# A change to a kernel

A Trainium2 kernel in raw Bass. Each change is traced through the code before it is run; then its result is given, and at the end why.

## The inputs

From the reference program:

~~~python
D_MODEL = 1024
BATCH = 1
SEQ = 256
DEPTH = 2
POOL_WINDOWS = (2, 4, 8, 16)
POOL_GROUP = 128
POOL_WIDTH = POOL_GROUP * len(POOL_WINDOWS)
ATTN_HEADS = 8
HEAD_DIM = 64
ATTN_WIDTH = ATTN_HEADS * HEAD_DIM
MOBA_BLOCK = 256
MOBA_TOPK = 3
Q_CHUNK = 64
RNN_BLOCKS = 10
RNN_BLOCK = 128
RNN_WIDTH = RNN_BLOCKS * RNN_BLOCK
RNN_CONV = 4
RG_C = 8.0
D_FF = 2816
FFN_CONV = 3
EPS = 1e-6
NEG_INF = -1e30
N_EVEN = (DEPTH + 1) // 2
N_ODD = DEPTH // 2
N_MIXERS = 2
N_SSD_LAYERS = (DEPTH + N_MIXERS - 1) // N_MIXERS
N_MLA_LAYERS = DEPTH // N_MIXERS
N_SUBLAYERS = 3
FFN_RES_WEIGHT = 0.5
NORM_EPS = 1e-6
SSD_EXPAND = 2
D_INNER = SSD_EXPAND * D_MODEL
SSD_HEAD_DIM = 64
SSD_HEADS = D_INNER // SSD_HEAD_DIM
SSD_GROUPS = 8
SSD_HEADS_PER_GROUP = SSD_HEADS // SSD_GROUPS
SSD_STATE = 128
SSD_CONV = 5
SSD_CHUNK = 128
SSD_CONV_CH = D_INNER + 2 * SSD_GROUPS * SSD_STATE
SSD_IN = D_INNER + SSD_CONV_CH + 2 * SSD_HEADS
SSD_NORM_GROUP = D_INNER // SSD_GROUPS
MLA_HEADS = 16
def setup_inputs(seed=0):
    out = dict(first_inputs(seed))
    for name, value in second_inputs(seed + 1).items():
        if name != "x":
            out[name + "_2"] = value
    return out
def setup_inputs(seed=0):
    import zlib
    import numpy as np
    out = dict(_drawn_inputs(seed))
    spreads = {}
    factors = {'pa_q_gain': 4.872,
     'pa_k_gain': 5.288,
     'rg_conv_b': 2.82,
     'rg_b_a': 8.0,
     'rg_b_x': 8.0,
     'ffn_conv_b': 4.939,
     'ssd_conv_b_2': 7.462,
     'ssd_d_2': 8.0,
     'ssd_norm_g_2': 3.054,
     'mla_q_norm_g_2': 8.0,
     'mla_kv_norm_g_2': 7.453,
     'mla_q_head_g_2': 8.0,
     'mla_k_head_g_2': 8.0}
    for name, (base, spread) in spreads.items():
        noise = np.random.default_rng([zlib.crc32(name.encode()), seed]).standard_normal(out[name].shape)
        drawn = base * np.exp(spread * noise) if base else spread * noise
        out[name] = jnp.asarray(drawn.astype(out[name].dtype))
    for name, factor in factors.items():
        out[name] = (out[name] * factor).astype(out[name].dtype)
    return out
~~~

## The kernel

This version passes the check below. Parts that the changes do not touch are left out, as marked.

~~~python
from contextlib import ExitStack
import numpy as np
import concourse.bass as bass
from concourse import mybir
F32 = mybir.dt.float32
F32R = mybir.dt.float32r
I32 = mybir.dt.int32
BF16 = mybir.dt.bfloat16
ALU = mybir.AluOpType
ACT = mybir.ActivationFunctionType
AX = mybir.AxisListType
P = 128
T = 256
D = 1024
KD = D // P
# ... lines 16 to 21 left out
RNN = 10
# ... lines 23 to 30 left out
STAGES = [("pa_in", 8), ("pa_out", 4), ("f0_up", 22), ("f0_down", 11),
          ("rg_in", 10), ("rg_out", 5), ("f1_up", 22), ("f1_down", 11),
          ("g00_up", 22), ("g00_down", 11), ("ssd_in", 25), ("ssd_out", 8),
          ("g01_up", 22), ("g01_down", 11), ("g10_up", 22), ("g10_down", 11),
          ("mla_in", 3), ("mla_uq", 4), ("mla_ukv", 2), ("mla_out", 4),
          ("g11_up", 22), ("g11_down", 11)]
# ... lines 37 to 41 left out
SLABS = dict(STAGES)
UPS = ["pa_in", "f0_up", "rg_in", "f1_up", "g00_up", "ssd_in", "g01_up", "g10_up",
       "mla_in", "g11_up"]
EV0, OD0, _e, _o = {}, {}, 0, 0
for _name in UPS:
    EV0[_name], OD0[_name] = _e, _o
    _e += (SLABS[_name] + 1) // 2
    _o += SLABS[_name] // 2
RESID, SUMS, HID, _h = {}, {}, {}, 0
for _name, _s in STAGES:
    if _name.endswith(("down", "out")):
# ... lines 53 to 73 left out
for _name, _s in [("ident", 128), ("ones", 128), ("pair64", 128),
# ... lines 75 to 77 left out
    _c += _s
NCON = _c
TWO_PI = float(2 * np.pi)
ROUND = float(3 << 22)
_t1 = 6.28125
_t2 = float(np.float32(np.round((2 * np.pi - _t1) * 2 ** 22) / 2 ** 22))
TURN = (_t1, _t2, float(np.float32(2 * np.pi - _t1 - _t2)))
DOWN = {"f0_up": "f0_down", "f1_up": "f1_down", "g00_up": "g00_down", "g01_up": "g01_down",
        "g10_up": "g10_down", "g11_up": "g11_down"}
MODS_PER = {"f0_down": 2, "f1_down": 2, "g00_up": 2, "g00_down": 2, "g01_up": 2, "g01_down": 2,
            "g10_up": 2, "g10_down": 2}
def units_after():
# ... lines 90 to 96 stand in the diff
            counts[n] = done
    for n in range(1, NSLABS):
        counts[n] = max(counts[n], counts[n - 1])
    return counts
class Steps:
    def __init__(self, eng, sem):
# ... lines 103 to 109 left out
    def link(self, ins):
        self.wait(self.put(ins))
# ... lines 112 to 118 left out
def build(nc, x, slabs, par, con, tab, small, cvec, pos, wmod, out):
    with ExitStack() as ctx:
# ... lines 121 to 129 left out
        X = sb("X", [P, KD, T])
        XH = sb("XH", [P, KD, T], F32R)
        XL = sb("XL", [P, KD, T], F32R)
# ... lines 133 to 138 left out
        S = sb("S", [P, 4096])
        PAR = sb("PAR", [P, NPAR])
        CN = sb("CN", [P, NCON])
        modw = sb("modw", [P, MODW, D])
        cond = sb("cond", [P, D])
        posi = sb("posi", [P, T], I32)
        MOD = sb("MOD", [P, 2 * 72])
        MG = sb("MG", [P, 2 * 24])
        GT = sb("GT", [P, 2 * 24])
        R = sb("R", [P, 2 * T])
        c4 = sb("c4", [P, 4 * RNN])
        tiny = sb("tiny", [P, 256])
# ... lines 151 to 169 left out
        VT1 = A1[:, 10:14, :].rearrange("p (k a) t -> p k (a t)", k=2)
        VT2 = A2[:, 0:8, :].rearrange("p (k a) t -> p k (a t)", k=2)
        KPS, KR = A2[:, 8, :], A2[:, 9, :]
        PAD = 16
        UP = over("UP", [P, 3, 4, PAD + T], F32, hh_at)
        VRAW = over("VRAW", [P, 4, T], F32, hl_at)
# ... lines 176 to 183 stand in the diff
            pooled pool_mixed cat_hi scores_ready shift_ready exp_ready prob_ready
            turn_ready turned_ready head_ready head_kept ri_ready it_ready ix_ready rg_exp
            rg_arg rg_root silu_ready dt_z dt_u dt_log exponents_ready xs_turn xs_turned
            col_turn cols_ready cb_ready expo_ready decay_ready mt_ready y_ready yz_ready
            ysq_ready ysum_ready ysum_kept yroot_ready ydiag_ready yspread_ready yn_ready
            yh_ready decay_made lat_kept lat_sum lat_root lat_hi pe_scaled rope_summed
# ... lines 190 to 203 left out
        ident, ones = con_mat("ident"), con_mat("ones")
# ... lines 205 to 207 left out
        def _(sp):
            sp.dma_start(X[:], x).then_inc(q["par_loaded"], 16)
            sp.dma_start(CN[:], con).then_inc(q["par_loaded"], 16)
            sp.dma_start(PAR[:], par).then_inc(q["par_loaded"], 16)
            def load(k, n, i=None):
                sp.wait_ge(q["lo_ready"], plus(2 * (n - RAW + 1), i, 2 * RAW))
                src = slabs[n] if i is None else slabs[i * RAW + n]
                sp.dma_start(raw[:, k, :], src).then_inc(raw_loaded[k], 16)
            for n in range(RAW):
                sp.dma_start(raw[:, n, :], slabs[n]).then_inc(raw_loaded[n], 16)
# ... lines 218 to 228 left out
            for k in range(4):
                sp.wait_ge(q["resid_ready"], RESID["g11_down"] + 2 * k + 2)
                sp.dma_start(out[:, 2 * k:2 * k + 2, :], X[:, 2 * k:2 * k + 2, :]).then_inc(q["out_stored"], 16)
            sp.wait_ge(q["out_stored"], 64)
        @block.tensor
        def _(pe):
            mm = nc.tensor.matmul
            def three(dst, n, j, xh, xl, start):
                k = n % SPLIT
                wh, wl = hi[:, k, j * P:(j + 1) * P], lo[:, k, j * P:(j + 1) * P]
                mm(dst, wh, xh, start=start, stop=False, skip_group_check=True)
                mm(dst, wh, xl, start=False, stop=False, skip_group_check=True)
                return mm(dst, wl, xh, start=False, stop=False, skip_group_check=True)
            def up_slab(stage, s, i=None):
# ... lines 243 to 246 left out
                for m in range(2):
                    pe.wait_ge(q["lo_ready"], plus(2 * n + m + 1, i, 8))
                    for kt in range(KD):
                        last = three(bank[n % 4][:, m * T:(m + 1) * T], n, m * KD + kt,
                                     XH[:, kt, :], XL[:, kt, :], start=(m == 0 and kt == 0))
                last.then_inc(q["slab_used"], 1)
            def first_up_slab(stage, preps):
                n = N0[stage]
                pe.wait_ge(q["lo_ready"], 2 * n + 2)
                for kt in range(KD):
                    pe.wait_ge(q["x_ready"], KD * (preps - 1) + kt + 1)
                    for m in range(2):
                        last = three(bank[n % 4][:, m * T:(m + 1) * T], n, m * KD + kt,
                                     XH[:, kt, :], XL[:, kt, :], start=(m == 0 and kt == 0))
                last.then_inc(q["slab_used"], 1)
            def up_stage(stage, preps, between=None):
                loops = SLABS[stage] // 4 - 1 if SLABS[stage] >= 16 and between is None else 0
                first_up_slab(stage, preps)
                for s in range(1, 4 if loops else SLABS[stage]):
# ... lines 266 to 268 left out
                if loops:
# ... lines 270 to 272 left out
                    for s in range(4 + 4 * loops, SLABS[stage]):
                        up_slab(stage, s)
            def down_slab(stage, s, i=None):
                n = N0[stage] + s
                pe.wait_ge(q["h_ready"], plus(HID[stage] + s + 1, i, 4))
                for kk in range(2):
                    pe.wait_ge(q["lo_ready"], plus(2 * n + kk + 1, i, 8))
                    for m in range(KD):
# ... lines 281 to 285 left out
                        last = three(bank[4 + m // 2][:, m % 2 * T:(m % 2 + 1) * T], n, kk * KD + m,
                                     xh, xl, start=False)
                return last.then_inc(q["slab_used"], 1)
            def down_stage(stage, before=None):
                pe.wait_ge(q["h_ready"], HID[stage] + 1)
                for b in range(4, 8):
                    mm(bank[b][:, 0:2], zero[:, :], zero[:, 0:2], start=True, stop=False,
                       skip_group_check=True)
                loops = SLABS[stage] // 4 if SLABS[stage] > 8 else 0
                if loops:
                    with pe.Fori(0, loops) as i:
                        for s in range(4):
                            down_slab(stage, s, i)
                for s in range(4 * loops, SLABS[stage] - 1):
                    if before is not None:
                        before(s)
                    down_slab(stage, s)
                s = SLABS[stage] - 1
                n = N0[stage] + s
                pe.wait_ge(q["h_ready"], HID[stage] + s + 1)
                pe.wait_ge(q["lo_ready"], 2 * n + 2)
                for m in range(KD):
                    for kk in range(2):
                        last = three(bank[4 + m // 2][:, m % 2 * T:(m % 2 + 1) * T], n, kk * KD + m,
                                     HH[:, 2 * s + kk, :], HL[:, 2 * s + kk, :], start=False)
                    if m % 2 and m < KD - 1:
                        last.then_inc(q["pair_summed"], 1)
                last.then_inc(q["slab_used"], 1)
            norms = [0]
# ... lines 315 to 331 stand in the diff
                        pe.wait_ge(q["exp_ready"], done + h - 1)
                    for j in range(2):
                        last = mm(bank[h % 2][:, j * T:(j + 1) * T], query(h, j), key(h),
                                  start=(j == 0), stop=(j == 1), skip_group_check=True)
                    last.then_inc(q["scores_ready"], 1)
                def turn(h):
# ... lines 338 to 340 left out
                    for k in range(2):
                        for j in range(2):
                            at = (h % 2) * 512 + j * T + k * P
                            last = nc.tensor.transpose(bank[2 + h % 2][:, k * T + j * P:k * T + (j + 1) * P],
                                                       S[:, at:at + P], ident)
                    last.then_inc(q["turn_ready"], 1)
                def output(h):
                    pe.wait_ge(q["turned_ready"], done + h + 1)
                    pair, row = h // 2, h % 2 * 64
                    if row == 0 and pair >= 2:
                        pe.wait_ge(q["head_kept"], pairs + pair - 1)
                    for k in range(2):
                        at = 1024 + (h % 2) * 512 + k * T
                        last = mm(bank[4 + pair % 2][row:row + 64, 0:T], value(h, k),
                                  S[:, at:at + T], start=(k == 0), stop=(k == 1), skip_group_check=True)
# ... lines 356 to 368 left out
            def qk_sum(s):
                pe.wait_ge(q["qk_squares"], s - 1)
                mm(bank[2 + s][:, :], con_mat("pair64"), S[:, (s - 2) * 512:(s - 1) * 512],
# ... lines 372 to 375 left out
            for j in range(2):
                for v in range(4):
                    last = nc.tensor.transpose(bank[2 + j][:, v * P:(v + 1) * P],
                                               VRAW[:, v, j * P:(j + 1) * P], ident)
# ... lines 380 to 387 left out
            for g in range(4):
                last = mm(bank[6 + g // 2][:, g % 2 * T:(g % 2 + 1) * T], SW[:, g, :],
                          UP[:, 0, g, PAD:PAD + T], start=(g % 2 == 0), stop=(g % 2 == 1),
                          skip_group_check=True)
# ... lines 392 to 395 left out
            down_stage("f0_down")
            norm()
            def gates(s):
# ... lines 399 to 402 left out
                mm(bank[4 + s % 2][:, 0:T], SW[:, 4 + s, :], S[:, at:at + T], start=True, stop=False,
                   skip_group_check=True)
                mm(bank[4 + s % 2][:, T:2 * T], SW[:, 14 + s, :], S[:, at:at + T], start=False,
                   stop=True, skip_group_check=True).then_inc(q["ri_ready"], 1)
# ... lines 407 to 472 left out
            for h in range(SSD_H):
# ... lines 474 to 477 left out
                pair, row = h // 2, h % 2 * 64
                if row == 0 and pair >= 2:
                    pe.wait_ge(q["yz_ready"], pair - 1)
# ... lines 481 to 488 left out
            def spread(g):
# ... lines 490 to 492 left out
                mm(bank[g % 4][:, 0:T], ones, A2[:, g, :], start=True, stop=True).then_inc(q["yspread_ready"], 1)
# ... lines 494 to 519 left out
            pe.wait_ge(q["x_ready"], 88)
# ... lines 521 to 554 left out
            def mk_spread(u):
# ... lines 556 to 558 left out
                mm(bank[6 + u % 2][:, :], ones, S[:, 2048 + u % 2 * 512:2560 + u % 2 * 512], start=True,
                   stop=True).then_inc(q["mk_spread"], 1)
            for s in range(2):
                n = N0["mla_ukv"] + s
                for m in range(8):
# ... lines 564 to 570 left out
                    for kt in range(2):
                        last = three(bank[m // 2][:, m % 2 * T:(m % 2 + 1) * T], n, 2 * m + kt,
                                     XH[:, 3 + kt, :], XL[:, 3 + kt, :], start=(m % 2 == 0 and kt == 0))
# ... lines 574 to 580 left out
            for r in range(4):
                j, half = r % 2, r // 2
                for v in range(8):
                    last = nc.tensor.transpose(bank[r][:, v * 64:(v + 1) * 64],
                                               A1[64:P, 8 * half + v, j * P:(j + 1) * P],
                                               CN[64:P, CON["ident"] + 64:CON["ident"] + P])
# ... lines 587 to 598 left out
            down_stage("g11_down")
        @block.scalar
        def _(act):
# ... lines 602 to 611 left out
            def down_stage(stage, between={}):
                loops = SLABS[stage] // 4 if SLABS[stage] > 8 and not between else 0
                if loops:
                    with act.Fori(0, loops) as i:
                        for s in range(4):
                            split_hi(N0[stage] + s + 2, i)
                for s in range(4 * loops, SLABS[stage] - 1):
                    split_hi(N0[stage] + s + 2)
                    if s in between:
                        between[s]()
            norms = [0]
            def norm(stage, layer=0, shift=None, bank_of_sums=3, then=None):
                k = norms[0]
                norms[0] += 1
                f(tiny[:, 61:62], tiny[:, 60:61], ACT.Sqrt)
                for m, w in ((0, 2), (2, 2), (4, 2), (6, 1), (7, 1)):
                    if k:
                        act.wait_ge(q["resid_ready"], 8 * (k - 1) + m + w)
                    f(S[:, m * T:(m + w) * T], X[:, m:m + w, :].rearrange("p a t -> p (a t)"),
                      ACT.Square).then_inc(q["squares_ready"], w)
# ... lines 632 to 639 stand in the diff
                    if shift is None:
                        f(XH[:, kt, :], S[:, kt * T:(kt + 1) * T], ACT.Copy).then_inc(q["xh_ready"], 1)
                    else:
                        f(XH[:, kt, :], S[:, kt * T:(kt + 1) * T], ACT.Identity,
                          bias=MOD[:, 72 * layer + shift + kt:72 * layer + shift + kt + 1]).then_inc(q["xh_ready"], 1)
                if then is not None:
                    f(tiny[:, 61:62], tiny[:, 60:61], then)
            def conv_ffn(stage, layer):
                def pair(p, i=None):
                    b = p % 2
                    for side in range(2):
# ... lines 651 to 653 left out
                        if side == 0 and p >= 2:
                            act.wait_ge(q["h_ready"], plus(HID[DOWN[stage]] + p - 1, i, 2))
                        for m in range(2):
                            k = 2 * p + m + 22 * side
                            last = f(S[:, b * 1024 + side * 512 + m * T:b * 1024 + side * 512 + (m + 1) * T],
                                     bank[n % 4][:, m * T:(m + 1) * T], ACT.Identity,
                                     scale=col(f"fconv{layer}", 88 + k, i, 4),
                                     bias=col(f"fconvb{layer}", k, i, 4))
                        last.then_inc(q["lin_ready"], 1)
                    e, v = up_count(stage, 2 * p + 1)
                    act.wait_ge(e, plus(v, i, 2))
                    f(S[:, 2048 + b * 512:2560 + b * 512], S[:, b * 1024 + 512:b * 1024 + 1024],
                      ACT.Gelu_apprx_tanh).then_inc(q["gelu_ready"], 1)
                pair(0)
                pair(1)
                with act.Fori(0, 4) as i:
                    pair(2, i)
                    pair(3, i)
                pair(10)
            def gated_ffn(stage):
                def pair(p, i=None):
# ... lines 675 to 678 left out
                    if p >= 2:
                        act.wait_ge(q["h_ready"], plus(HID[DOWN[stage]] + p - 1, i, 2))
# ... lines 681 to 683 left out
                pair(0)
                pair(1)
                with act.Fori(0, 4) as i:
                    pair(2, i)
                    pair(3, i)
                pair(10)
            def attention(done, heads, scale, scores, cat, pairs):
                def exps(h):
# ... lines 692 to 694 left out
                    for j in range(2):
                        at = h % 2 * 512 + j * T
                        last = f(S[:, at:at + T], scores(h, j), ACT.Exp, scale=scale(h, j),
                                 bias=tiny[:, h % 2 * 8 + 2 + j:h % 2 * 8 + 3 + j],
# ... lines 699 to 726 left out
            for s in range(8):
# ... lines 728 to 740 left out
                if 3 <= s <= 6:
                    at = 2048 + (s - 3) * 512
                    act.wait_ge(q["qk_var"], s - 2)
                    f(S[:, at:at + 512], S[:, at:at + 512], ACT.Sqrt).then_inc(q["qk_norm"], 1)
# ... lines 745 to 752 left out
            for g in range(4):
                last = f(CAT1[:, g, :], bank[6 + g // 2][:, g % 2 * T:(g % 2 + 1) * T], ACT.Copy,
                         scale=col("pool_scale", g))
# ... lines 756 to 763 left out
            def softplus_1():
                f(tiny[:, 20:30], col_span("lam", 10), ACT.Abs).then_inc(q["act_steps"], 1)
                act.wait_ge(q["act_steps"], 2)
                f(tiny[:, 20:30], tiny[:, 20:30], ACT.Exp, scale=-1.0).then_inc(q["decay_z"], 1)
# ... lines 768 to 773 left out
            def gate_tanhs(s):
                act.wait_ge(q["ri_ready"], s + 1)
                f(A1[:, s, :], bank[4 + s % 2][:, 0:T], ACT.Tanh, scale=0.5,
                  bias=c4[:, 2 * RNN + s:2 * RNN + s + 1])
                f(S[:, 512 + s % 2 * T:512 + (s % 2 + 1) * T], bank[4 + s % 2][:, T:2 * T], ACT.Tanh,
                  scale=0.5, bias=c4[:, 3 * RNN + s:3 * RNN + s + 1]).then_inc(q["it_ready"], 1)
            act.wait_ge(q["c4_ready"], 1)
            for s in range(RNN):
# ... lines 782 to 787 left out
                f(S[:, s % 2 * T:(s % 2 + 1) * T], bank[n % 4][:, T:2 * T], ACT.Identity,
                  scale=col("rconv", 30 + s), bias=col("rconvb", s)).then_inc(q["lin_ready"], 1)
# ... lines 790 to 793 left out
            for s in range(RNN):
                at = 1024 + s * T
                f(S[:, at:at + T], A1[:, s, :], ACT.Tanh, scale=c4[:, s:s + 1],
                  bias=c4[:, s:s + 1]).then_inc(q["act_steps"], 1)
                act.wait_ge(q["act_steps"], 2 + RNN + s + 1)
                f(A1[:, s, :], A1[:, s, :], ACT.Exp, scale=c4[:, RNN + s:RNN + s + 1],
                  bias=c4[:, RNN + s:RNN + s + 1]).then_inc(q["rg_exp"], 1)
            for s in range(RNN):
                at = 1024 + s * T
                act.wait_ge(q["rg_arg"], s + 1)
                f(S[:, at:at + T], S[:, at:at + T], ACT.Sqrt).then_inc(q["rg_root"], 1)
# ... lines 805 to 823 left out
            for s in range(25):
# ... lines 825 to 827 left out
                if s < 16:
                    if s >= 2:
                        act.wait_ge(q["silu_ready"], s - 1)
                    for m in range(2):
                        last = f(S[:, s % 2 * 512 + m * T:s % 2 * 512 + (m + 1) * T],
                                 bank[n % 4][:, m * T:(m + 1) * T], ACT.Identity,
                                 scale=col("sconv", 64 + 2 * s + m), bias=col("sconvb", 2 * s + m))
                    last.then_inc(q["lin_ready"], 1)
                    if s:
                        ssd_silu(s - 1)
                elif s == 16:
                    ssd_silu(15)
                    f(S[0:64, 2048:2304], bank[n % 4][0:64, 0:T], ACT.Identity,
                      bias=PAR[0:64, COL["dt_bias"]:COL["dt_bias"] + 1]).then_inc(evacuated[0], 1)
# ... lines 842 to 844 left out
                if s == 17:
# ... lines 846 to 848 left out
                    f(S[0:64, 2304:2560], S[0:64, 2304:2560], ACT.Exp, scale=-1.0).then_inc(q["dt_z"], 1)
# ... lines 850 to 857 left out
            for h in range(SSD_H):
# ... lines 859 to 865 left out
                f(E[:, 2:6:3, :], bank[b + 1][:, T:2 * T].rearrange("p (a t) -> p a t", a=2), ACT.Exp,
                  bias=cols[:, 3, 32 + h:33 + h]).then_inc(q["decay_made"], 1)
                act.wait_ge(q["decay_made"], h + 1)
                f(E[:, 1, :], E[:, 1, :], ACT.Copy, scale=cols[:, 0, h:h + 1])
                f(E[:, 2, :], E[:, 2, :], ACT.Copy, scale=cols[:, 1, 32 + h:33 + h]).then_inc(q["decay_ready"], 1)
# ... lines 871 to 875 left out
            f(tiny[:, 80:96], tiny[:, 64:80], ACT.Sqrt, scale=1.0 / 256, bias=tiny[:, 59:60]).then_inc(q["yroot_ready"], 1)
# ... lines 877 to 910 left out
            f(tiny[:, 118:120], bank[4][:, 2:4], ACT.Sqrt, scale=1.0 / 256, bias=tiny[:, 59:60])
            f(R[64:P, 0:T], bank[5][64:P, 0:T], ACT.Sqrt, scale=1.0 / 256,
              bias=tiny[64:P, 59:60]).then_inc(q["lat_root"], 1)
            for u in range(8):
# ... lines 915 to 925 left out
                f(S[:, 1024 + u % 2 * 512:1536 + u % 2 * 512], src[:, :], ACT.Copy,
                  scale=col("mqh")).then_inc(q["mq_kept"], 1)
            act.wait_ge(q["mq_var"], 1)
            f(tiny[:, 160:192], tiny[:, 128:160], ACT.Sqrt, bias=tiny[:, 59:60]).then_inc(q["mq_root"], 1)
            act.wait_ge(q["mq_ready"], 8)
            for u in range(8):
# ... lines 932 to 939 left out
                f(KH[0:64, 2 * u:2 * u + 2, :], src[0:64, :].rearrange("p (a t) -> p a t", a=2), ACT.Copy,
                  scale=PAR[0:64, COL["mkh"]:COL["mkh"] + 1])
                f(A1[64:P, 2 * u:2 * u + 2, :], src[64:P, :].rearrange("p (a t) -> p a t", a=2),
                  ACT.Copy).then_inc(q["mk_kept"], 1)
                if u % 4 == 3:
                    s = u // 4
                    act.wait_ge(q["mk_var"], s + 1)
                    f(tiny[:, 224 + 16 * s:240 + 16 * s], tiny[:, 192 + 16 * s:208 + 16 * s], ACT.Sqrt,
                      bias=tiny[:, 59:60]).then_inc(q["mk_root"], 1)
# ... lines 949 to 959 left out
            down_stage("g11_down")
        @block.vector
        def _(dve):
            v = nc.vector
            step = Steps(dve, q["vec_steps"])
            stt = v.scalar_tensor_tensor
# ... lines 966 to 975 left out
            def down_stage(stage, between={}, mods=0):
                loops = SLABS[stage] // 4 if SLABS[stage] > 8 and not between and not mods else 0
                if loops:
                    with dve.Fori(0, loops) as i:
                        for s in range(4):
                            split_lo(N0[stage] + s + 2, i)
                for s in range(4 * loops, SLABS[stage] - 2):
# ... lines 983 to 1004 stand in the diff
                            dve.wait_ge(q["pair_summed"], 3 * SUMS[stage] // 4 + k + 1)
                        else:
                            dve.wait_ge(q["slab_used"], N0[stage] + SLABS[stage])
                    else:
                        n = N0[stage] + k
                        b = n % 4
                        if k < 3:
                            split_lo(n + 2, halves=(0, 1) if k < 2 else (0,))
                        dve.wait_ge(q["slab_used"], n + 1)
                    if gate is None and k < 3:
                        v.tensor_tensor(X[:, 2 * k:2 * k + 2, :], two(bank[b][:, :]), X[:, 2 * k:2 * k + 2, :],
                                        ALU.add).then_inc(q["resid_ready"], 2)
                    elif gate is None:
                        for m in (6, 7):
                            v.tensor_tensor(X[:, m, :], bank[b][:, m % 2 * T:(m % 2 + 1) * T], X[:, m, :],
                                            ALU.add).then_inc(q["resid_ready"], 1)
                    else:
                        for m in (2 * k, 2 * k + 1):
                            stt(out=X[:, m, :], in0=bank[b][:, m % 2 * T:(m % 2 + 1) * T],
                                scalar=GT[:, gate + m:gate + m + 1], in1=X[:, m, :],
                                op0=ALU.mult, op1=ALU.add).then_inc(q["resid_ready"], 1)
                split_lo(following, halves=(1,))
            norms = [0]
# ... lines 1028 to 1039 stand in the diff
                    if shift is None:
                        last = v.tensor_tensor(XL[:, kt, :], S[:, kt * T:(kt + 1) * T], high, ALU.subtract)
                    else:
                        last = stt(out=XL[:, kt, :], in0=S[:, kt * T:(kt + 1) * T],
                                   scalar=MOD[:, shift + kt:shift + kt + 1], in1=high,
                                   op0=ALU.add, op1=ALU.subtract)
# ... lines 1046 to 1052 stand in the diff
                rest(KD - 2)
                rest(KD - 1)
                split_lo(N0[stage] + 1)
            units = [0]
            def modulation(count):
                for n in range(units[0], min(units[0] + count, MODS)):
                    w = modw[:, n % MODW, :]
                    dve.wait_ge(mod_loaded[n % MODW], 16 * (n // MODW + 1))
                    if n == 0:
                        dve.wait_ge(q["cond_ready"], 1)
                    v.tensor_tensor_reduce(out=w, in0=w, in1=cond[:, :], scale=1.0, scalar=0.0, op0=ALU.mult,
                                           op1=ALU.add, accum_out=MOD[:, n:n + 1]).then_inc(q["mod_used"], 1)
                    if n % 24 == 23:
                        modulation_ready(n // 24)
                units[0] = min(units[0] + count, MODS)
            def modulation_ready(g):
                M, at = MOD[:, 24 * g:24 * g + 24], 8 * g
                dve.wait_ge(q["mod_used"], 24 * g + 24)
                step.link(v.tensor_tensor(M, M, col_span("bmod", 24, 24 * g), ALU.add))
                stt(out=MG[:, at:at + 8], in0=M[:, 8:16], scalar=1.0, in1=col_span("ng", 8, at),
                    op0=ALU.add, op1=ALU.mult)
                v.tensor_scalar(GT[:, at:at + 8], M[:, 16:24], 1.0 if g % 3 == 1 else 0.5, None,
                                ALU.mult).then_inc(q["mod_ready"], 1)
            def hidden(buf, stage, p, i=None, made=None):
# ... lines 1077 to 1081 left out
                v.tensor_tensor(hl, two(buf), hh.bitcast(F32), ALU.subtract).then_inc(q["h_ready"], 1)
            def conv_ffn(stage, layer, gelus):
                def pair(p, i=None):
                    b = p % 2
                    for side in range(2):
                        n = N0[stage] + 2 * p + side
                        split_lo(n + 2, i)
                        dve.wait_ge(q["lin_ready"], plus(LIN[stage] + 2 * p + side + 1, i, 4))
                        marks = []
                        for tap in (1, 2):
                            for m in range(2):
# ... lines 1093 to 1097 left out
                                last = stt(out=z, in0=bank[n % 4][:, m * T:(m + 1) * T - tap],
                                           scalar=col(f"fconv{layer}", (2 - tap) * 44 + k, i, 4), in1=z,
                                           op0=ALU.mult, op1=ALU.add)
# ... lines 1101 to 1103 left out
                    dve.wait_ge(q["gelu_ready"], plus(gelus + p + 1, i, 2))
# ... lines 1105 to 1109 left out
                pair(0)
                pair(1)
                with dve.Fori(0, 4) as i:
                    step.enter(i, 12)
                    pair(2, i)
                    pair(3, i)
                    step.leave(4)
                pair(10)
            def gated_ffn(stage, mods=0):
                def gated_pair(p, i=None):
# ... lines 1120 to 1136 left out
                    v.tensor_tensor(hl, two(buf), hh.bitcast(F32), ALU.subtract).then_inc(q["h_ready"], 1)
                if mods:
                    for p in range(11):
                        gated_pair(p)
                        modulation(mods)
# ... lines 1142 to 1150 left out
            def attention(done, heads, scale=None, slopes=None):
                def maxima(h):
# ... lines 1153 to 1155 left out
                    else:
# ... lines 1157 to 1159 left out
                        step.link(stt(out=buf, in0=DIST, scalar=slopes[h] / scale, in1=bank[h % 2][:, :],
                                      op0=ALU.mult, op1=ALU.add))
                        s = two(buf)
                    t = tiny[:, h % 2 * 8:h % 2 * 8 + 8]
                    step.link(v.tensor_reduce(t[:, 0:2], s, AX.X, ALU.max))
                    if scale is None:
                        stt(out=t[:, 2:4], in0=t[:, 0:2], scalar=-1.0, in1=tiny[:, 160 + 2 * h:162 + 2 * h],
                            op0=ALU.mult, op1=ALU.mult).then_inc(q["shift_ready"], 1)
                    else:
                        v.tensor_scalar(t[:, 2:4], t[:, 0:2], -scale, None, ALU.mult).then_inc(q["shift_ready"], 1)
                maxima(0)
                for h in range(heads):
# ... lines 1172 to 1175 left out
                    step.link(v.reciprocal(t[:, 6:8], t[:, 4:6]))
# ... lines 1177 to 1182 left out
            def cat_lo(cat):
                for k in range(4):
                    dve.wait_ge(q["cat_hi"], 4 * cats[0] + k + 1)
                    v.tensor_tensor(XL[:, 2 * k:2 * k + 2, :], cat[:, 2 * k:2 * k + 2, :],
                                    XH[:, 2 * k:2 * k + 2, :].bitcast(F32), ALU.subtract).then_inc(q["x_ready"], 2)
                cats[0] += 1
            def log1p_rest(z, u, lg, tmp, y, out_):
                step.link(v.tensor_scalar(tmp, u, 1.0, None, ALU.is_equal))
                step.link(stt(out=u, in0=u, scalar=-1.0, in1=tmp, op0=ALU.add, op1=ALU.add))
                step.link(v.reciprocal(u, u))
                step.link(v.tensor_tensor(lg, lg, u, ALU.mult))
                step.link(v.tensor_tensor(lg, lg, tmp, ALU.add))
                step.link(v.tensor_tensor(lg, lg, z, ALU.mult))
                return stt(out=out_, in0=y, scalar=0.0, in1=lg, op0=ALU.max, op1=ALU.add)
            v.memset(tiny[:, 60:61], 1.0)
            v.memset(tiny[:, 59:60], EPS)
            v.memset(zero[:, :], 0.0).then_inc(q["zero_ready"], 1)
            dve.wait_ge(q["par_loaded"], 48)
# ... lines 1201 to 1207 stand in the diff
                at = 2048 + (s - 2) * 512
                dve.wait_ge(q["qk_norm"], s - 1)
                stt(out=A1[:, 2 * (s - 2):2 * (s - 1), :], in0=two(bank[s][:, :] if s < 4 else bank[s - 4][:, :]),
                    scalar=col("q_gain" if s < 4 else "k_gain"), in1=two(S[:, at:at + 512]),
                    op0=ALU.mult, op1=ALU.mult).then_inc(evacuated[s % 2], 1)
            for s in range(8):
                split_lo(s + 2)
                if 3 <= s <= 6:
                    dve.wait_ge(q["qk_sum"], s - 2)
                    at = 2048 + (s - 3) * 512
                    step.link(v.tensor_scalar(S[:, at:at + 512], bank[1 + s][:, :], 1.0 / HD1, EPS,
                                              ALU.mult, ALU.add))
                    v.reciprocal(S[:, at:at + 512], S[:, at:at + 512]).then_inc(q["qk_var"], 1)
# ... lines 1221 to 1224 left out
            residual("pa_out")
# ... lines 1226 to 1228 left out
            def softplus_1():
                dve.wait_ge(q["decay_z"], 2)
                v.tensor_scalar(u, z, 1.0, None, ALU.add).then_inc(q["decay_u"], 1)
# ... lines 1232 to 1239 left out
            down_stage("f0_down", {3: softplus_1, 4: softplus_2}, mods=MODS_PER["f0_down"])
            residual("f0_down")
            norm("rg_in", "nmix1")
            def gated_input(s):
                t = S[:, 512 + s % 2 * T:512 + (s % 2 + 1) * T]
                dve.wait_ge(q["it_ready"], s + 1)
                step.link(v.tensor_scalar(t, t, 0.5, 0.5, ALU.mult, ALU.add))
                v.tensor_tensor(IX[:, s, :], t, S[:, s % 2 * T:(s % 2 + 1) * T], ALU.mult).then_inc(q["ix_ready"], 1)
            for s in range(RNN):
                n = N0["rg_in"] + s
                split_lo(n + 2)
                dve.wait_ge(q["lin_ready"], LIN["rg_in"] + s + 1)
                for tap in (1, 2, 3):
                    zt = S[:, s % 2 * T + tap:(s % 2 + 1) * T]
                    last = stt(out=zt, in0=bank[n % 4][:, T:2 * T - tap], scalar=col("rconv", (3 - tap) * 10 + s),
                               in1=zt, op0=ALU.mult, op1=ALU.add)
# ... lines 1256 to 1261 left out
            for s in range(RNN):
# ... lines 1263 to 1265 left out
                stt(out=th, in0=sq, scalar=1.0, in1=th, op0=ALU.add, op1=ALU.mult).then_inc(q["rg_arg"], 1)
            dve.wait_ge(q["ix_ready"], RNN)
            for s in range(RNN):
# ... lines 1269 to 1271 left out
                step.link(v.tensor_tensor_scan(IX[:, s, :], a, th, 0.0, ALU.mult, ALU.add))
# ... lines 1273 to 1275 left out
                if s % 2:
                    last.then_inc(q["h_ready"], 1)
            down_stage("rg_out")
            residual("rg_out")
# ... lines 1280 to 1303 left out
            for s in range(25):
                n = N0["ssd_in"] + s
                split_lo(n + 2)
                if s < 16:
                    dve.wait_ge(q["lin_ready"], LIN["ssd_in"] + s + 1)
# ... lines 1309 to 1329 left out
                if s == 17:
                    dve.wait_ge(q["dt_z"], 1)
                    v.tensor_scalar(S[0:64, 2560:2816], S[0:64, 2304:2560], 1.0, None,
                                    ALU.add).then_inc(q["dt_u"], 1)
                if s == 20:
# ... lines 1335 to 1340 left out
                    v.tensor_tensor_scan(z2[0:32, :], u2[0:32, :], t2[0:32, :], 0.0, ALU.mult, ALU.add)
                    step.link(v.tensor_tensor_scan(z2[32:64, ::-1], u2[32:64, :], t2[32:64, ::-1], 0.0,
                                                   ALU.mult, ALU.add))
# ... lines 1344 to 1351 left out
            def gate_y(pair):
                t = S[:, 2048 + pair % 2 * T:2048 + (pair % 2 + 1) * T]
                dve.wait_ge(q["y_ready"], 2 * pair + 2)
                step.link(stt(out=t, in0=XS[:, pair, :], scalar=col("skip", pair),
                              in1=bank[6 + pair % 2][:, 0:T], op0=ALU.mult, op1=ALU.add))
                if pair % 2 and pair >= 3:
                    v.tensor_copy(tiny[:, 61 + pair:63 + pair], bank[6 + pair % 2][:, T:T + 2])
                v.tensor_tensor(A1[:, pair, :], A1[:, pair, :], t, ALU.mult).then_inc(q["yz_ready"], 1)
            for h in range(SSD_H):
# ... lines 1361 to 1366 left out
                stt(out=E[:, 0, :], in0=E[:, 0, :], scalar=cols[:, 0, h:h + 1], in1=E[:, 4, :],
                    op0=ALU.mult, op1=ALU.add)
                step.wait(m5)
                step.link(stt(out=E[:, 3, :], in0=E[:, 3, :], scalar=cols[:, 1, h:h + 1], in1=E[:, 5, :],
                              op0=ALU.mult, op1=ALU.add))
# ... lines 1372 to 1383 left out
            step.link(v.reciprocal(tiny[:, 96:112], tiny[:, 80:96]))
            def diagonal(g):
                for j in range(2):
                    last = v.tensor_scalar(A2[:, g, j * P:(j + 1) * P], ident,
                                           tiny[:, 96 + 2 * g + j:97 + 2 * g + j], None, ALU.mult)
                last.then_inc(q["ydiag_ready"], 1)
            def group_rest(g):
                dve.wait_ge(q["yh_ready"], g + 1)
                v.tensor_tensor(HL[:, 2 * g:2 * g + 2, :], A1[:, 2 * g:2 * g + 2, :],
                                HH[:, 2 * g:2 * g + 2, :].bitcast(F32), ALU.subtract).then_inc(q["h_ready"], 1)
            diagonal(0)
            diagonal(1)
            for g in range(SSD_G):
                if g + 2 < SSD_G:
                    diagonal(g + 2)
                dve.wait_ge(q["yspread_ready"], g + 1)
                for k in (2 * g, 2 * g + 1):
                    last = stt(out=A1[:, k, :], in0=A1[:, k, :], scalar=col("snorm", k), in1=bank[g % 4][:, 0:T],
                               op0=ALU.mult, op1=ALU.mult)
                last.then_inc(q["yn_ready"], 1)
                if g:
                    group_rest(g - 1)
            group_rest(SSD_G - 1)
            down_stage("ssd_out")
            residual("ssd_out", 8)
            norm("g01_up", 16, 48)
            gated_ffn("g01_up", mods=MODS_PER["g01_up"])
            down_stage("g01_down", mods=MODS_PER["g01_down"])
            residual("g01_down", 16)
            norm("g10_up", 24, 72)
            gated_ffn("g10_up", mods=MODS_PER["g10_up"])
            down_stage("g10_down", mods=MODS_PER["g10_down"])
            residual("g10_down", 24)
# ... lines 1417 to 1419 left out
            for k in range(5):
                dve.wait_ge(q["lat_hi"], k + 1)
                v.tensor_tensor(XL[:, k, :], A1[:, k, :], XH[:, k, :].bitcast(F32),
                                ALU.subtract).then_inc(q["x_ready"], 1 if k < 4 else 4)
# ... lines 1424 to 1427 left out
            step.link(v.reciprocal(tiny[:, 120:124], tiny[:, 116:120]))
            step.link(stt(out=tiny[:, 124:128], in0=tiny[:, 120:124], scalar=1.0 / 96, in1=tiny[:, 120:124],
                          op0=ALU.mult, op1=ALU.mult))
            dve.wait_ge(q["rope_summed"], 1)
            step.link(v.tensor_tensor(KR[64:P, :], bank[6][64:P, 0:T], R[64:P, 0:T], ALU.mult))
# ... lines 1433 to 1449 left out
            step.link(v.reciprocal(raw_q, fac_q))
            step.link(stt(out=heads_of(fac_q, 16), in0=heads_of(raw_q, 16), scalar=96 ** -0.5,
                          in1=per_head(120, 16), op0=ALU.mult, op1=ALU.mult))
            def key_diagonal(u):
                if u >= 2:
                    dve.wait_ge(q["mk_spread"], u - 1)
                for k in range(4):
                    at = 224 + 4 * u + k
                    last = v.tensor_scalar(S[:, 2048 + u % 2 * 512 + k * P:2048 + u % 2 * 512 + (k + 1) * P],
                                           ident, tiny[:, at:at + 1], None, ALU.mult)
                last.then_inc(q["mk_diag"], 1)
            for s in range(2):
# ... lines 1462 to 1466 left out
                v.tensor_tensor(heads_of(raw_k, 8), heads_of(raw_k, 8), per_head(112, 8),
                                ALU.add).then_inc(q["mk_var"], 1)
                dve.wait_ge(q["mk_root"], s + 1)
                step.link(v.reciprocal(raw_k, fac_k))
# ... lines 1471 to 1483 left out
                v.tensor_scalar(VT2[:, j, half * 512:(half + 1) * 512], bank[r][:, :], tiny[:, 122 + j:123 + j],
                                None, ALU.mult).then_inc(q["mv_turned"], 1)
            attention(HEADS1, MLA_H)
            cat_lo(A1)
            residual("mla_out", 32)
# ... lines 1489 to 1495 stand in the diff
            step = Steps(pool, q["pool_steps"])
            step.link(g.memset(UP[:, :, :, 0:PAD], 0.0))
            pool.dma_start(cond[:, :], cvec).then_inc(q["cond_loaded"], 16)
            pool.dma_start(posi[:, :], pos).then_inc(q["late_loaded"], 16)
            pool.dma_start(A2[:, 0:12, :].rearrange("p a t -> p (a t)"), small).then_inc(q["late_loaded"], 16)
            pool.dma_start(A2[:, 12:16, :].rearrange("p a t -> p (a t)"), tab[:, 0:4 * T]).then_inc(q["late_loaded"], 16)
# ... lines 1502 to 1505 left out
            for lvl in range(4):
# ... lines 1507 to 1509 left out
                if lvl == 0:
                    step.link(g.tensor_tensor(dst[:, :, PAD:], prev[:, :, PAD:], prev[:, :, PAD - w:PAD - w + T], ALU.add))
                else:
                    step.link(g.tensor_tensor(dst[:, lvl:, PAD:], prev[:, lvl:, PAD:],
                                              prev[:, lvl:, PAD - w:PAD - w + T], ALU.add))
# ... lines 1515 to 1522 left out
def _up_slabs(w):
    m = w.shape[1] // P
    t = w.reshape(KD, P, m, P).transpose(2, 1, 0, 3).reshape(m // 2, 2, P, KD * P)
    return t.transpose(0, 2, 1, 3).reshape(m // 2, P, SLAB)
def _down_slabs(w):
    k = w.shape[0] // P
    return w.reshape(k // 2, 2, P, D).transpose(0, 2, 1, 3).reshape(k // 2, P, SLAB)
# ... lines 1530 to 1532 left out
def _constants():
# ... lines 1534 to 1536 left out
    con[:, CON["ident"]:CON["ident"] + P] = np.eye(P, dtype=f)
    con[:, CON["ones"]:CON["ones"] + P] = 1
# ... lines 1539 to 1557 left out
def _layout(i):
# ... lines 1559 to 1564 left out
    ssd_in = np.concatenate([ssd[:, 4096:6144], ssd[:, 2048:4096], ssd[:, 6144:6208],
                             np.zeros((D, 2 * P - 64), f32), ssd[:, 0:2048]], axis=1)
    mla_in = np.concatenate([mla[:, 0:640], np.zeros((D, 64), f32), mla[:, 640 + rope]], axis=1)
# ... lines 1568 to 1579 left out
    slabs = ([_up_slabs(i["pa_w_in"][0]), _up_slabs(i["pa_w_out"][0])] + ffn1(0)
# ... lines 1581 to 1584 left out
    slabs = np.concatenate(slabs, axis=0)
# ... lines 1586 to 1629 left out
~~~

## The check

Each version is built for the chip and then run in the instruction-level simulator with its race detector on. The run must end, and the outputs must be finite and agree with the reference within bounds. A version can fail by a data race, a semaphore race, a deadlock, NaN or inf, wrong values, a read of memory that it has not written, or a refusal by the build. The simulator fills memory that was never written with NaN and refuses most reads of bytes that still belong to an earlier tile.

## Change 1, to the kernel above

~~~diff
--- before.py
+++ after.py
@@ -90,7 +90,7 @@
     done, counts = 0, [0] * NSLABS
     for name, per in MODS_PER.items():
         slabs, first = SLABS[name], N0[name]
-        last = [first + s + 2 for s in range(slabs - 2)] if name.endswith("down") else \
+        last = [first + s + 2 for s in range(slabs - 3)] if name.endswith("down") else \
                [min(first + 2 * p + 3, NSLABS - 1) for p in range(slabs // 2)]
         for n in last:
             done = min(done + per, MODS)
@@ -176,8 +176,8 @@
         CAT1 = over("CAT1", [P, KD, T], F32, hl_at + 4 * T * 4)
         bank = [ctx.enter_context(nc.psum_tensor(f"bank{b}", [P, 512], F32)) for b in range(8)]
         names = """par_loaded late_loaded hi_ready lo_ready slab_used even_evacuated odd_evacuated
-            x_ready h_ready pair_summed resid_ready squares_ready squares_folded sum_ready
-            norm_ready diag_ready spread_ready scaled_ready xh_ready lin_ready gelu_ready
+            x_ready h_ready pair_summed resid_ready squares_ready sum_ready
+            norm_ready scaled_ready xh_ready lin_ready gelu_ready
             first_queries vec_steps act_steps pool_steps identr_ready cond_ready cond_loaded
             mod_used mod_ready zero_ready angle_ready table_ready decay_z
             decay_u decay_l c4_ready qk_squares qk_sum qk_var qk_norm v_turned vt_ready
@@ -315,17 +315,12 @@
             def norm(bank_of_sums=3):
                 k = norms[0]
                 norms[0] += 1
-                sums = bank[bank_of_sums]
-                pe.wait_ge(q["squares_folded"], k + 1)
-                for m in (0, 1, 6, 7):
-                    if m >= 6:
-                        pe.wait_ge(q["squares_ready"], 8 * k + m + 1)
-                    for j in range(2):
-                        last = mm(sums[:, j:j + 1], S[:, m * T + j * P:m * T + (j + 1) * P], ones[:, 0:1],
-                                  start=(m == 0 and j == 0), stop=False, skip_group_check=True)
+                sums = bank[bank_of_sums][:, 0:T]
+                for m in range(KD):
+                    pe.wait_ge(q["squares_ready"], 8 * k + m + 1)
+                    last = mm(sums, ones, S[:, m * T:(m + 1) * T], start=(m == 0), stop=(m == KD - 1),
+                              skip_group_check=True)
                 last.then_inc(q["sum_ready"], 1)
-                pe.wait_ge(q["diag_ready"], k + 1)
-                mm(bank[4][:, 0:T], ones, R[:, 0:T], start=True, stop=True).then_inc(q["spread_ready"], 1)
             def attention(done, heads, query, key, value, pairs):
                 def scores(h):
                     if h >= 2:
@@ -632,8 +627,9 @@
                 if k == 0:
                     split_hi(0)
                 act.wait_ge(q["sum_ready"], k + 1)
-                f(tiny[:, 52:54], bank[bank_of_sums][:, 0:2], ACT.Sqrt, scale=1.0 / D,
-                  bias=tiny[:, 59:60]).then_inc(q["norm_ready"], 1)
+                for j in range(2):
+                    f(R[:, j * P:(j + 1) * P], bank[bank_of_sums][:, j * P:(j + 1) * P], ACT.Sqrt, scale=1.0 / D,
+                      bias=tiny[:, 59:60]).then_inc(q["norm_ready"], 1)
                 split_hi(N0[stage] + 1)
                 for kt in range(KD):
                     act.wait_ge(q["scaled_ready"], 8 * k + kt + 1)
@@ -983,22 +979,13 @@
                     split_lo(N0[stage] + s + 2)
                     if s in between:
                         between[s]()
-                    modulation(mods)
-            def fold_squares(k):
-                for pair in (1, 2):
-                    dve.wait_ge(q["squares_ready"], 8 * k + 2 * pair + 2)
-                    last = v.tensor_tensor(S[:, 0:2 * T], S[:, 0:2 * T], S[:, 2 * pair * T:2 * (pair + 1) * T],
-                                           ALU.add)
-                    if pair == 1:
-                        step.link(last)
-                last.then_inc(q["squares_folded"], 1)
-            def residual(stage, gate=None, more=True):
+                    if s < SLABS[stage] - 3:
+                        modulation(mods)
+            def residual(stage, gate=None):
                 following = N0[stage] + SLABS[stage]
                 if stage in HID:
                     split_lo(following, halves=(0,))
                 for k in range(4):
-                    if k == 3 and more:
-                        fold_squares(norms[0])
                     if stage in HID:
                         b = 4 + k
                         if k < 3:
@@ -1028,12 +1015,10 @@
             def norm(stage, gain=None, shift=None):
                 k = norms[0]
                 norms[0] += 1
-                dve.wait_ge(q["norm_ready"], k + 1)
-                step.link(v.reciprocal(tiny[:, 54:56], tiny[:, 52:54]))
                 for j in range(2):
-                    last = v.tensor_scalar(R[:, j * P:(j + 1) * P], ident, tiny[:, 54 + j:55 + j], None, ALU.mult)
-                last.then_inc(q["diag_ready"], 1)
-                dve.wait_ge(q["spread_ready"], k + 1)
+                    dve.wait_ge(q["norm_ready"], 2 * k + j + 1)
+                    last = v.reciprocal(R[:, j * P:(j + 1) * P], R[:, j * P:(j + 1) * P])
+                step.link(last)
                 def rest(kt):
                     dve.wait_ge(q["xh_ready"], 8 * k + kt + 1)
                     high = XH[:, kt, :].bitcast(F32)
@@ -1046,7 +1031,7 @@
                     last.then_inc(q["x_ready"], 1)
                 for kt in range(KD):
                     g = col(gain, kt) if shift is None else MG[:, gain + kt:gain + kt + 1]
-                    stt(out=S[:, kt * T:(kt + 1) * T], in0=X[:, kt, :], scalar=g, in1=bank[4][:, 0:T],
+                    stt(out=S[:, kt * T:(kt + 1) * T], in0=X[:, kt, :], scalar=g, in1=R[:, 0:T],
                         op0=ALU.mult, op1=ALU.mult).then_inc(q["scaled_ready"], 1)
                     if kt >= 2:
                         rest(kt - 2)
@@ -1201,7 +1186,6 @@
             v.tensor_copy(identr[:, :], ident)
             v.tensor_copy(selr[:, :], con_mat("select", 64))
             v.tensor_copy(maskr[:, :], CN[:, CON["mask_f"]:CON["mask_f"] + 2 * P]).then_inc(q["identr_ready"], 1)
-            fold_squares(0)
             split_lo(0)
             norm("pa_in", "nmix0")
             def head_norm(s):
@@ -1489,7 +1473,7 @@
             norm("g11_up", 40, 120)
             gated_ffn("g11_up")
             down_stage("g11_down")
-            residual("g11_down", 40, more=False)
+            residual("g11_down", 40)
         @block.gpsimd
         def _(pool):
             g = nc.gpsimd
~~~

### Trace

1. The hunks, in order.
 - `units_after`: a "down" stage now counts `range(slabs - 3)` modulation slots instead of `range(slabs - 2)`.
 - Names: `squares_folded`, `diag_ready` and `spread_ready` are dropped.
 - PE `norm`: eight matmuls of `ones` by a 256-column square go into `bank[bank_of_sums][:, 0:T]`. The spread into `bank[4]` is gone.
 - ACT `norm`: two Sqrts from that bank into `R[:, 0:T]`, so `norm_ready` rises by 2 per norm.
 - DVE `down_stage`: `modulation(mods)` runs only if `s < SLABS[stage] - 3`. `fold_squares` and `more` go.
 - DVE `norm`: reciprocal in place on R, and the scaling reads `R[:, 0:T]`.
 - `fold_squares(0)` and `more=False` go at the call sites.

2. Arithmetic and shapes of the new sum. `ones` is 128×128, so each output partition gets the column sum over all 128 partitions, and accumulating m = 0..7 gives the sum over 1024 channels on every partition. `start=(m == 0)` occurs once in the bank. The output has 256 fp32 columns, 1 KiB, inside one bank. Sqrt with `scale=1.0 / D` and EPS, then the reciprocal, gives 1/rms per token, broadcast over partitions. Operands are legal: TensorE writes PSUM, ACT reads PSUM and writes SBUF, and DVE works on SBUF. The values are right.

3. Semaphore counts. `squares_ready` rises 2+2+2+1+1 = 8 per norm, and PE waits for 8k+1 to 8k+8. `norm_ready` gives 2k+1 and 2k+2, and DVE waits for exactly `2 * k + j + 1`. `sum_ready` still rises once per norm. The counts agree.

4. Does the scaling read a stale R? `step.link(last)` waits for the second reciprocal. The first is an earlier instruction on the same in-order VectorE, with a whole operation between it and the scaling. The Trainium skill's VectorE page says that a semaphore removes the stale read, and the wait on the second, later reciprocal covers the first as well; both halves are covered.

5. Does a scaling write S while PE still reads squares? DVE writes S only after `norm_ready`, which follows ACT's wait on `sum_ready`, which is on PE's last matmul. Closed. Is R overwritten by ACT while the previous norm's scaling reads it? ACT's Sqrt follows squares that waited on `resid_ready` of a later DVE residual. Closed.

6. The lost wait `squares_folded`: PE can now start at `squares_ready` 8k+1, when only residual k = 0 is finished. For stages in HID the residual reads banks 4 to 7 and the default sums bank is 3, so they are disjoint. For the 4-slab stages that go through `b = n % 4`, the early start matters: with N0 = 8, `pa_out` uses banks 0, 1, 2, 3; with N0 = 234, `mla_out` uses 2, 3, 0, 1. The `bank_of_sums` argument at those two calls is in omitted lines, so nothing is concluded there.

7. The modulation schedule. Question: do enough units finish before each consumer? `down_stage` with mods has loops = 0 and runs s = 0..8 for 11 slabs. Before, this gave 9 calls of 2 = 18 units. Now `s < 8` gives 8 calls, 16 units. `gated_ffn` with mods runs 11 calls, 22 units. `units_after` is edited to match, 8 entries per down stage, so loads and uses agree.

8. Running totals, in the order of `MODS_PER`:
 - f0_down: 16 (was 18).
 - f1_down: 32 (was 36).
 - g00_up: 54 (was 58).
 - g00_down: 70 (was 76).
 - g01_up: 92 (was 98).
 - g01_down: 108 (was 116).
 - g10_up: 130 (was 138).
 - g10_down: the cap, which is 144 if MODS equals the width of MOD.

9. Consumers. `modulation_ready(g)` runs when `n % 24 == 23`, and it alone among the printed lines writes `MG[:, 8g:8g+8]` and `GT[:, 8g:8g+8]`.
 - g00_up uses group 0 and needs 24 units: 32 are done.
 - The SSD sublayer uses group 1 (`residual("ssd_out", 8)`) and needs 48: 70 are done.
 - `norm("g01_up", 16, 48)` reads `MG[:, 16:24]`, which is group 2 and needs unit n = 71, so 72 units. Only 70 are done.
 - `norm("g10_up", 24, 72)` needs 96: 108 are done.
 - mla needs 120: 130 are done.
 - g11 needs 144: reached.
 One consumer is short, by two units.

10. Could another call supply units 70 and 71 before that norm? `MODS_PER` lists no ssd stage, and `units_after`, printed whole, counts no unit between g00_down and g01_up. The printed `down_stage("ssd_out")` passes no mods, so it calls `modulation(0)`. Parts of the SSD section on DVE are left out; the printed accounting has no unit there. After the norm, `gated_ffn("g01_up", mods=...)` runs its first pair and then `modulation(2)` on n = 70, 71, which writes MG group 2. That follows the norm in DVE program order.

11. What the norm then computes. For kt = 0, `g = MG[:, 16:17]` is a column of MG that nothing has written. The scaling `S = X * g * R` has a NaN scalar, since unwritten memory holds NaN. `MOD[:, 48:56]` was written by units 48 to 55 but lacks its bias, which is added only by `modulation_ready(2)`. The check fails a read of memory that the kernel has not written, so a run that reached this scaling would stop there. Before the change, 76 ≥ 72 closed this.

12. Could it hang instead? The printed ACT and DVE norms contain no wait on `mod_ready`, and the adjacent DVE lines `residual("ssd_out", 8)` and `norm("g01_up", 16, 48)` have none between them. ACT's call is in omitted lines; a wait for `mod_ready` of 3 there would block, because DVE's `rest` needs `xh_ready`. No printed line shows such a wait.

13. Ranking. The unwritten gain is met on every schedule, from program order on DVE alone. The sums bank after `pa_out` and `mla_out` is undecided. The new norm arithmetic holds. The forecast is that NaN appears at the scaling in g01_up's norm, a read of never-written MG; a hang is the lesser alternative.

Verdict before the run: it produces NaN or inf (chance of passing: 10 in 100).

### Result

The version deadlocked.

~~~text
DeadlockException: Deadlock detected!
simulate(): machine quiescent with 50 timeline(s) still parked — deadlock:
  core 0 I-13594: parked on SemWait { wait: SyncWait { sync_type: semaphore, id: 126, ant_name: Some("mod_ready"), wait_mode: sem_ge_imm, wait_value: Some(3), wait_reg: None }, receive_overhead_ns: 8 }
  core 0 I-17145: parked on SemWait { wait: SyncWait { sync_type: semaphore, id: 113, ant_name: Some("norm_ready"), wait_mode: sem_ge_imm, wait_value: Some(13), wait_reg: None }, receive_overhead_ns: 7 }
[cut]
~~~

## Trying a fix

Step 9 found the shortage: 70 units, 72 needed for `mod_ready` 3. Step 12's hang is I-13594, likely ACT; I-17145, `norm_ready` 13, is DVE's norm k = 6, `g01_up`. The message is cut. Restoring the ninth slot in both places gives 76; a larger `MODS_PER` would alter more.

~~~diff
--- before.py
+++ after.py
@@ -91,5 +91,5 @@
     for name, per in MODS_PER.items():
         slabs, first = SLABS[name], N0[name]
-        last = [first + s + 2 for s in range(slabs - 3)] if name.endswith("down") else \
+        last = [first + s + 2 for s in range(slabs - 2)] if name.endswith("down") else \
                [min(first + 2 * p + 3, NSLABS - 1) for p in range(slabs // 2)]
         for n in last:
@@ -980,6 +980,5 @@
                     if s in between:
                         between[s]()
-                    if s < SLABS[stage] - 3:
-                        modulation(mods)
+                    modulation(mods)
             def residual(stage, gate=None):
                 following = N0[stage] + SLABS[stage]
~~~

Both the load schedule and the DVE calls again give 18 units per down stage, so 76 units precede the `g01_up` norm and groups 0 to 5 all finish in time, as in the passing version. The new norm stays. What remains open is the sums bank after `mla_out`: its matmuls may now start when only the first residual pair is done, and the bank argument stands in left-out lines. A race there could have been hidden by the deadlock. Chance of passing: 77 in 100.

The patched version passed the check.

The run confirms that the shortage is cured and that the new norm passes, the sums bank after `mla_out` included; the patched version was not run on a chip. Naming ACT as waiter guesses at left-out lines. The patch gives up the change's shorter modulation schedule; neither hunk was tested alone. "a larger `MODS_PER` would alter more" is false: `"f0_down": 3` alone gives 24 + 16 + 22 + 16 = 78, untested.

## Why change 1 failed

The rule comes from the code: a wait never ends if its increment can come only after it, directly or through the waits of other engines. In the printed code the third group is completed only by `gated_ffn("g01_up", ...)`, after DVE's `g01_up` norm; that norm is parked on `norm_ready` 13, which ACT's Sqrt has to give, and ACT is the likely waiter on `mod_ready` 3. Before the change, the ninth `modulation` call of each down stage put the third group's last unit ahead of the `g01_up` norm, with four units to spare. A chip would hang as well (not run); the Trainium skill's page on debugging hangs lists unsatisfiable semaphore waits as a cause.

The trace in hindsight. Steps 7 to 10 reached the cause. Step 12 weighed the hang but chose the wrong symptom. It relied on no printed line showing a wait on `mod_ready`, and step 13 then ranked NaN first.

The printed code has `.then_inc(q["mod_ready"], 1)` in `modulation_ready`, so some engine presumably waits for it. ACT reads `MOD[:, 72 * layer + shift + kt:72 * layer + shift + kt + 1]` as a bias, and DVE writes MOD, so ACT is the natural waiter. A wait for the third group before this norm, which this norm's data call for, gives a hang before any NaN can be read.

Step 12's mechanism is also off. It had DVE stopped at `xh_ready` in `rest`. The message shows a wait on `norm_ready`, which DVE reaches earlier in its norm, so the scaling that step 11 relied on never ran. For the same reason step 13 is wrong that the unwritten gain is met on every schedule from program order on DVE alone: DVE's norm has to wait for ACT first.

Step 6 left the sums bank undecided; the patched version keeps those lines and passes. Step 9 gave mla 130 units, but `g10_down` runs before the mla stages and brings the total to the cap of 144; the slip changes nothing, as the need is 120.

To carry over. When a change cuts the work interleaved into earlier stages, recount the running total against each consumer's need. If it falls short and the producer signals through a semaphore, look for the hang at that wait before an unwritten read.
